# A change to a kernel

A Trainium2 kernel in raw Bass. Each change is traced through the code before it is run; then its result is given, and at the end why.

## The inputs

From the reference program:

~~~python
D_MODEL = 1024
BATCH = 1
SEQ = 512
DEPTH = 2
CHUNK = 64
Q_BLOCK = 128
RMS_EPS = 1e-6
ROPE_BASE = 10000.0
RET_HEADS = 8
RET_QK_DIM = D_MODEL // RET_HEADS
RET_V_DIM = 2 * RET_QK_DIM
RET_QK_WIDTH = RET_HEADS * RET_QK_DIM
RET_WIDTH = RET_HEADS * RET_V_DIM
RET_IN = 2 * RET_QK_WIDTH + 2 * RET_WIDTH
MLA_HEADS = 8
MLA_NOPE = 128
MLA_ROPE = 64
MLA_V = 128
MLA_WIDTH = MLA_HEADS * MLA_V
Q_LORA = 384
KV_LORA = 256
MLA_IN = Q_LORA + MLA_WIDTH
N_A_LAYERS = DEPTH // 2
N_B_LAYERS = DEPTH - N_A_LAYERS
CONV_WIDTH = 3
N_HEADS = 8
HEAD_DIM = D_MODEL // (2 * N_HEADS)
V_HEAD_DIM = 2 * HEAD_DIM
QK_WIDTH = N_HEADS * 2 * HEAD_DIM
V_WIDTH = N_HEADS * V_HEAD_DIM
D_FF = ((8 * D_MODEL // 3 + 127) // 128) * 128
PLE_DIM = 256
N_BUCKETS = 32
MAX_DISTANCE = 128
EPS = 1e-6
_drawn_inputs = setup_inputs
def setup_inputs(seed=0):
    out = dict(first_inputs(seed))
    for name, value in second_inputs(seed + 1).items():
        if name != "x":
            out[name + "_2"] = value
    return out
def setup_inputs(seed=0):
    import zlib
    import numpy as np
    out = dict(_drawn_inputs(seed))
    spreads = {}
    factors = {'g_q_lat': 3.591,
     'g_post_b': 3.555,
     'g_pre_ple_2': 19.901,
     'g_post_mix_2': 3.103,
     'g_post_ffn_2': 3.372,
     'g_post_ple_2': 3.399,
     'g_kv_2': 3.153,
     'g_subln_2': 4.283}
    for name, (base, spread) in spreads.items():
        noise = np.random.default_rng([zlib.crc32(name.encode()), seed]).standard_normal(out[name].shape)
        drawn = base * np.exp(spread * noise) if base else spread * noise
        out[name] = __import__('jax').numpy.asarray(drawn.astype(out[name].dtype))
    for name, factor in factors.items():
        out[name] = (out[name] * factor).astype(out[name].dtype)
    return out
~~~

## The kernel

This version passes the check below. Parts that the changes do not touch are left out, as marked.

~~~python
import math
import numpy as np
import concourse.bass as bass
from concourse import mybir
F32 = mybir.dt.float32
F32R = mybir.dt.float32r
I32 = mybir.dt.int32
ALU = mybir.AluOpType
ACT = mybir.ActivationFunctionType
AXX = mybir.AxisListType.X
P = 128
KD = 8
# ... lines 13 to 24 left out
D0 = 8192
# ... lines 26 to 35 left out
def rope_q(h):
    return tuple(192 * (h + i // 32 % 2) + 128 + 32 * (i // 64) + i % 32 for i in range(128))
def nope_q(h):
    return tuple(range(192 * h, 192 * h + 128))
# ... lines 40 to 110 left out
def weight_order():
    out = []
    def tile(name, c, K):
        out.extend((name, k, c) for k in range(K))
# ... lines 115 to 141 left out
    for h in range(1, 8):
        tile("w_in_a", h, KD)
        tile("w_in_a", h + 8, KD)
        pair("w_in_a", (16 + 2 * h, 17 + 2 * h), KD)
        tile("w_in_a", 32 + 2 * h, KD)
# ... lines 147 to 161 stand in the diff
            if h < 7:
                tile("w_uq", rope_q(h + 1), 3)
        if h < 7:
            tile("w_uk", h + 1, 2)
            tile("w_uq", nope_q(h + 1), 3)
# ... lines 167 to 199 left out
BLOCK = {b: i for i, b in enumerate(ORDER) if b is not None}
# ... lines 201 to 205 left out
class Counts:
    def __init__(self):
        self.value, self.n, self.handles = {}, {}, None
    def begin(self, handles):
        self.n, self.handles = {}, handles
    def tick(self, sem, *events, by=1):
        self.n[sem] = self.n.get(sem, 0) + by
        if self.handles is None:
            for e in events:
                self.value[e] = (sem, self.n[sem])
            return None, by
        return self.handles[sem], by
    def at(self, *event):
        if self.handles is None:
            return None, 1
        sem, n = self.value[event]
        return self.handles[sem], n
# ... lines 223 to 228 left out
class Slot:
    def __init__(self, ap):
        self.ap, self.tenant = ap, None
class Ring:
    def __init__(self, slots):
        self.slots, self.n = list(slots), 0
    def next(self):
        b = self.slots[self.n % len(self.slots)]
        self.n += 1
        return b
class Net:
# ... lines 240 to 242 left out
        self.tick, self.at = self.c.tick, self.c.at
        self.alloc()
        self.place, self.prior, self.smalls, self.smn, self.nheld = {}, {}, {}, 0, 0
        self.y_tenants = {}
        self.plan()
    def alloc(self):
# ... lines 249 to 254 left out
        self.FR = sb("FR", 8192 + 23040, F32R)
        self.MK = self.FR[:, D0 + 22528:D0 + 22784]
        self.X = sb("X", 4096, F32)
        self.R = sb("R", 512, F32)[:, :]
        self.R2 = sb("R2", 512, F32)[:, :]
# ... lines 260 to 268 left out
        self.acc = sb("acc", 512, F32)
        self.bank = [Slot(ctx.enter_context(nc.psum_tensor(f"pb{i}", [P, 512], F32))[:, :]) for i in range(8)]
        self.tmps = [Slot(self.T[:, 512 * i:512 * i + 512]) for i in range(6)]
        self.Y = [self.FD[:, 512 * m:512 * m + 512] for m in range(8)]
        self.y_slots = [Slot(y) for y in self.Y]
        fr, fd = self.fr, self.fd
        self.ret_qk = [fr(D0 + 512 * i, 512) for i in range(4)]
        self.ret_v = fr(D0 + 2048, 2048)
        self.ret_s = fr(D0 + 4096, 2560)
        self.ret_z = fr(D0 + 6656, 16384)
        self.ret_tab = fd(0, 1024)
        self.ret_dec = [fd(1024 + 512 * i, 512) for i in range(2)]
        self.ret_gate = [fd(2048 + 512 * i, 512) for i in range(4)]
        self.ret_on = fd(4096, 1024)
        self.gn = self.keep[:, 8:24]
        self.lat_k = [fr(D0 + 1024 * i, 1024) for i in range(2)]
        self.lat_v = [fr(D0 + 2048 + 2048 * i, 2048) for i in range(2)]
        self.lat_qn = [fr(D0 + 6144 + 1024 * i, 1024) for i in range(2)]
        self.lat_ckv, self.lat_cq, self.lat_kr = fr(D0 + 8192, 2048), fr(D0 + 10240, 3072), fr(D0 + 13312, 2048)
        self.lat_qr = [fr(D0 + 15360 + 1024 * i, 1024) for i in range(2)]
        self.lat_pt = fr(D0 + 17408, 4096)
        self.lat_z = fr(0, 8192)
        self.lat_gate = [fd(512 * i, 512) for i in range(8)]
        self.lat_tab = fd(4096, 1024)
        self.mix_e = fr(D0, 8192)
        self.onehot, self.rb = self.FD[0:33, 4096:4736], self.FD[0:33, 4736:4744]
        self.ffn_at = {"ffn0": [D0 + 512 * i for i in range(2 * NF)],
                       "ffn1": [512 * i for i in range(16)] + [D0 + 512 * i for i in range(12)]
                       + [D0 + 14336 + 512 * i for i in range(16)]}
        self.kept = [fd(4096, 512), fd(4608, 512), self.R2]
        self.dif_qz = fr(0, 8192)
        self.dif_pt = fr(D0, 4096)
        self.dif_k = [fr(D0 + 4096 + 1024 * i, 1024) for i in range(2)]
        self.dif_v = [fr(XAT["dif"] + 2048 * i, 2048) for i in range(2)]
# ... lines 303 to 305 left out
    def fr(self, o, n):
        return self.FR[:, o:o + n]
# ... lines 308 to 311 left out
    def xin(self, at):
        if at == "steps":
            return lambda part, k: self.fr(D0 + 1024 * k + 512 * part, 512)
        return lambda part, k: self.fr(at + part * 4096 + 512 * k, 512)
# ... lines 316 to 319 left out
        if key not in self.smalls:
# ... lines 321 to 326 left out
        if key not in self.smalls:
# ... lines 328 to 330 left out
    def seat(self, slot, *key):
        self.place[key], self.prior[key] = slot.ap, slot.tenant
        slot.tenant = key
# ... lines 334 to 360 left out
        tmp = self.tmp
# ... lines 362 to 384 left out
    def plan_ret(self):
        self.tmp = Ring(self.tmps)
        tmp, seat, bank = self.tmp, self.seat, self.bank
        pr, sr = Ring(bank[0:3]), Ring(bank[3:5])
# ... lines 389 to 400 left out
        for h in range(8):
# ... lines 402 to 413 left out
            if h < 7:
                for p in range(2):
                    seat(pr.next(), "ret", "v", h + 1, p)
                for e in range(2):
                    seat(pr.next(), "ret", "g", h + 1, e)
                    seat(tmp.next(), "t", "ret", "g", h + 1, e)
        self.ring = Ring(bank[0:6])
        self.plan_out("ret", self.ring, lambda: turn(7))
    def plan_lat(self):
        tmp, seat, bank = self.tmp, self.seat, self.bank
        self.plan_entry("lat")
        seat(tmp.next(), "t", "lat", "mask")
        for m in range(2):
            seat(tmp.next(), "t", "lat", "kv", m)
# ... lines 428 to 431 left out
        for m in range(3):
            seat(tmp.next(), "t", "lat", "cq", m)
        pr = Ring([bank[6]] + [self.ring.next() for _ in range(6)] + [bank[7]])
        for m in range(8):
            seat(pr.next(), "lat", "g", m)
            if m == 1:
# ... lines 438 to 454 stand in the diff
                seat(tm.next(), "t", "lat", x, h)
        def head(what, h):
            seat(pr.next(), "lat", what, h)
            seat(tm.next(), "t", "lat", what, h)
        def value(h):
            for p in range(2):
                seat(pr.next(), "lat", "v", h, p)
        def scores(h, i):
            seat(srg.next(), "lat", "s", h, i)
            seat(probs.next(), "t", "lat", "s", h, i)
        def turn(h, i):
            seat(ptr.next(), "lat", "t", h, i)
# ... lines 467 to 476 stand in the diff
            if after and not even:
                rope(h + 1)
            elif after:
                head("k", h + 1)
            if h:
# ... lines 482 to 492 left out
            if h and even:
                value(h)
# ... lines 495 to 504 left out
        seat = self.seat
        self.ring = pr = Ring(self.bank[0:6])
        self.plan_entry("mix")
        own, self.tmp = self.tmp, Ring(self.tmps + self.y_slots)
# ... lines 509 to 518 left out
        self.tmp = own
        self.y_tenants["mix"] = [y.tenant for y in self.y_slots]
        self.plan_out("mix", pr)
    def plan_ffn(self, s, L):
        seat, pr = self.seat, self.ring
        self.plan_entry(s)
        own, self.tmp = self.tmp, Ring(self.tmps + self.y_slots)
        tmp = self.tmp
# ... lines 527 to 541 left out
        self.tmp = own
        self.y_tenants[s] = [y.tenant for y in self.y_slots]
        self.plan_out(s, pr)
    def plan_ple(self, s):
        seat, pr = self.seat, self.ring
# ... lines 547 to 572 left out
    def plan_dif(self):
        seat, bank = self.seat, self.late_banks + self.bank[6:8]
# ... lines 575 to 579 left out
        pr, srg, ptr = Ring(bank[0:2]), Ring(bank[2:5]), Ring(bank[5:7])
        self.extra = [Slot(self.fd(4096, 512)), Slot(self.fd(4608, 512)), Slot(self.R2), Slot(self.acc[:, :])]
        own, self.tmp = self.tmp, Ring(self.tmps + self.extra)
        tmp = self.tmp
        def key(h):
            seat(pr.next(), "dif", "k", h)
            seat(tmp.next(), "t", "dif", "k", h)
        def value(c, p):
            seat(pr.next(), "dif", "v", c, p)
# ... lines 589 to 608 left out
        for h in range(8):
# ... lines 610 to 614 left out
            if h == 7:
                seat(bank[1], "dif", "o", 0)
                pr = Ring(bank[0:1])
# ... lines 618 to 637 left out
        self.tmp = own
# ... lines 639 to 656 left out
    def hi_to(self, act, block):
        while self.n_hi <= min(block // UNIT + AHEAD, NUNITS - 1):
            u = self.n_hi
            src, hi, _ = self.unit(u)
            if u == 0:
                hi, src = hi[:, 512:1024], src[:, 512:1024]
            act.wait_ge(*self.at("load", u))
            if u >= RING:
                act.wait_ge(*self.at("unit", u - RING))
            act.activation(hi, src, ACT.Copy).then_inc(*self.tick("w_hi", ("w_hi", u)))
            self.n_hi += 1
    def lo_to(self, dve, block):
        while self.n_lo <= min(block // UNIT + AHEAD, NUNITS - 1):
            u = self.n_lo
            src, hi, lo = self.unit(u)
            if u == 0:
                src, hi, lo = [x[:, 512:1024] for x in (src, hi, lo)]
            dve.wait_ge(*self.at("w_hi", u))
            dve.tensor_tensor(lo, src, hi.bitcast(F32), ALU.subtract).then_inc(*self.tick("w_lo", ("w_lo", u)))
            self.n_lo += 1
# ... lines 677 to 691 left out
    def pe_tile(self, pe, key, name, c, K, xin, ready=None, between=None):
        for w in self.freed(*key):
            pe.wait_ge(*w)
        for k in range(K):
# ... lines 696 to 699 left out
            done = [("pe", *key)] if k == K - 1 else []
            m.then_inc(*self.tick("pe_proj", ("unit", u), *done))
            if between and k in between:
                between[k]()
    def pe_wide(self, pe, s, sets, keys, K, ready, between, first=0):
        for k in range(first, K):
            for n, (name, c, xin) in enumerate(sets):
# ... lines 707 to 714 left out
                done = [("pe", *keys[n])] if k == K - 1 else []
                m.then_inc(*self.tick("pe_proj", ("unit", u), *done))
            if k in between:
                between[k]()
    def pe_natural(self, pe, s, h, name, cs, K, xin, ready=None, halves=range(2), between=None):
        for p in halves:
            for w in self.freed(s, "v", h, p):
                pe.wait_ge(*w)
            for t in (2 * p, 2 * p + 1):
                sl = slice(128 * t, 128 * t + 128)
                out = self.place[s, "v", h, p][:, 256 * (t % 2):256 * (t % 2) + 256]
                for k in range(K):
# ... lines 727 to 731 left out
                    done = [("pe", s, "v", h, p)] if k == K - 1 and t % 2 else []
                    m.then_inc(*self.tick("pe_proj", ("unit", u), *done))
# ... lines 734 to 755 left out
    def pe_sums(self, pe, key, ready, more=(), p=None):
# ... lines 757 to 770 left out
    def pe_spread(self, pe, key, p=None):
# ... lines 772 to 778 left out
        m.then_inc(*self.tick("pe_spread", ("spread", *key)))
    def act_spread(self, act, key, to):
        act.wait_ge(*self.at("spread", *key))
        act.activation(to, self.place["spread", *key], ACT.Copy).then_inc(
            *self.tick("r_copy", ("r", *key), ("free", "spread", *key)))
    def dve_rms(self, dve, key, D, out_scale=1.0, p=None):
# ... lines 785 to 792 left out
    def dve_rsqrt(self, dve, key, a, y, done, out_scale=1.0):
# ... lines 794 to 819 left out
    def dve_scaled(self, dve, s, k, p):
        name, base, _, _ = POST[s]
        t, b = self.place["t", s, "z", k], BEFORE[s]
        key, first = (s, "post", p), 8 - SPLIT[b]
        if k == 0:
            dve.wait_ge(*self.at("spread", *key))
# ... lines 826 to 835 left out
        dve.scalar_tensor_tensor(out=part(t, p), in0=part(self.Y[k], p), scalar=self.col(name, base + k),
                                 in1=part(self.place["spread", *key], p), op0=ALU.mult, op1=ALU.mult).then_inc(
            *self.tick("scaled", ("scaled", s, k, p), *read))
    def dve_added(self, dve, s, k, p=None, made=None):
        q = () if p is None else (p,)
        dve.wait_ge(*self.at("scaled", s, k, *(q or made or ())))
        done = [("x", s, k), ("free", "t", s, "z", k)] if p != 0 else []
        dve.tensor_tensor(part(self.xt(k), p), part(self.xt(k), p), part(self.place["t", s, "z", k], p),
                          ALU.add).then_inc(*self.tick("added", ("x", s, k, *q), *done))
    def act_rounded(self, act, s, k, p=None):
        q = () if p is None else (p,)
        for g, (name, base, at) in enumerate(GAINS[s]):
# ... lines 848 to 852 left out
    def act_square(self, act, s, k):
        act.wait_ge(*self.at("x", s, k))
        if k == 0:
            act.activation(self.acc[:, :], self.xt(k), ACT.Square).then_inc(*self.tick("sq", ("acc", s, "x", 0)))
# ... lines 857 to 860 left out
    def dve_square(self, dve, s, k):
        dve.wait_ge(*self.at("sq", s, k))
        dve.wait_ge(*self.at("acc", s, "x", k - 1))
        dve.tensor_tensor(self.acc[:, :], self.acc[:, :], self.place["t", s, "sq", k], ALU.add).then_inc(
# ... lines 865 to 867 left out
        for g, (name, base, at) in enumerate(GAINS[s]):
# ... lines 869 to 994 left out
    def pe_out_end(self, pe, s, first, xin):
        name, K = OUT[s]
        after = [t for t in BEFORE if BEFORE[t] == s][0]
# ... lines 998 to 1000 left out
        for p in range(2):
            for m in halved:
# ... lines 1003 to 1005 left out
                for k in range(K):
# ... lines 1007 to 1009 left out
                    done = ([("pe", *key)] if k == K - 1 else []) + ([("pe", s, "o", 7)] if (p, m, k) == (1, 7, K - 1)
                                                                     else [])
                    i.then_inc(*self.tick("pe_proj", ("unit", u), *done))
# ... lines 1013 to 1016 left out
    def pe_out_steps(self, pe, s, steps, xin, ready):
        name, K = OUT[s]
        for k, m in steps:
# ... lines 1020 to 1026 left out
            done = [("pe", *key)] if k == K - 1 else []
            i.then_inc(*self.tick("pe_proj", ("unit", u), *done))
    def act_out(self, act, s, between, waits):
# ... lines 1030 to 1034 left out
        self.act_kept(act, s, waits)
    def act_kept(self, act, s, waits):
        name, K = OUT[s]
        for w in waits:
            act.wait_ge(*self.at(*w))
        for m in range(8):
            if m >= 4:
                self.hi_to(act, BLOCK[name, K - 1, m] if m < 7 else self.out_lead(s))
            self.act_keep(act, s, m, None if m < 8 - SPLIT[s] else 0)
        self.hi_to(act, BLOCK[name, K - 1, 7])
    def act_keep(self, act, s, m, p=None):
# ... lines 1046 to 1048 left out
        if m == 0:
            act.activation(self.acc[:, :], b, ACT.Square).then_inc(*self.tick("osq", ("acc", s, "y", 0)))
# ... lines 1051 to 1068 left out
    def pool_out(self, pool, s):
        for m in range(1, 7):
            halved = s in SPLIT and m >= 8 - SPLIT[s]
            for p in (range(1 if (s, m) == ("ple1", 6) else 2) if halved else (None,)):
                pool.wait_ge(*self.at("osq", s, m, *(() if p is None else (p,))))
                pool.wait_ge(*self.at("acc", s, "y", m - 1))
                done = [("acc", s, "y", m)] if p is None else []
                done += [("acc", s, "y", m, x) for x in range(2) if p in (None, x)]
                done += [("free", "t", s, "osq", m)] if p != 0 else []
                acc = part(self.acc[:, :], p)
                pool.tensor_tensor(acc, acc, part(self.place["t", s, "osq", m], p), ALU.add).then_inc(
                    *self.tick("acc", *done))
# ... lines 1081 to 1083 left out
    def dve_rope(self, dve, t, key, bank, tab, tabw):
        A, B = self.place["t", t, "A", *key], self.place["t", t, "B", *key]
# ... lines 1086 to 1091 left out
        C, Sn = tab[:, 0:512], tab[:, 512:1024]
        dve.tensor_tensor(A, b, C, ALU.mult)
        dve.tensor_tensor(B[64:128, :], b[0:64, :], Sn[0:64, :], ALU.mult)
        dve.tensor_tensor(B[0:64, :], b[64:128, :], Sn[64:128, :], ALU.mult).then_inc(
            *self.tick("rope_mul", ("rope_mul", t, *key), ("free", *bank)))
    def pool_rope(self, pool, t, key):
        A, B = self.place["t", t, "A", *key], self.place["t", t, "B", *key]
# ... lines 1099 to 1109 stand in the diff
        dve.wait_ge(*self.at(*r))
        if reuse:
            dve.wait_ge(*self.at(*reuse))
        dve.tensor_tensor(g, self.place[bank], self.R, ALU.mult).then_inc(
            *self.tick("gate_in", ("gate_in", s, *key), ("free", *bank)))
        if not later:
            self.dve_gate_out(dve, s, key, g)
    def dve_gate_out(self, dve, s, key, g):
        t = ("t", s, "tanh", *key) if s == "lat" else ("t", s, "g", *key)
        dve.wait_ge(*self.at("tanh", s, *key))
        dve.scalar_tensor_tensor(out=g, in0=self.place[t], scalar=1.0, in1=g, op0=ALU.add, op1=ALU.mult).then_inc(
            *self.tick("gate", ("gate", s, *key), ("free", *t)))
# ... lines 1122 to 1194 left out
    def act_ret(self, act):
        qk, S, Z = self.ret_qk, self.ret_s, self.ret_z
        def qk_out(h, n):
            act.wait_ge(*self.at("rope", "ret", h, n))
# ... lines 1199 to 1214 left out
        def turn(h):
            for e in range(2):
                k = 2 * h + e
                act.wait_ge(*self.at("gated", k))
# ... lines 1219 to 1267 left out
    def dve_ret(self, dve):
        S, Z = self.ret_s, self.ret_z
# ... lines 1270 to 1273 left out
        def gate(h, e, later=False):
# ... lines 1275 to 1316 left out
        def turn(h):
            for e in range(2):
                k, key = 2 * h + e, ("ret", "t", h, e)
                dve.wait_ge(*self.at("pe", *key))
                dve.wait_ge(*self.at("gate", "ret", h, e))
# ... lines 1322 to 1325 left out
                dve.scalar_tensor_tensor(out=self.place["t", "ret", "t", h, e], in0=self.place[key],
                                         scalar=self.gn[:, k:k + 1], in1=self.ret_gate_of(h, e), op0=ALU.mult,
                                         op1=ALU.mult).then_inc(*self.tick("gated", ("gated", k), ("free", *key)))
# ... lines 1329 to 1378 left out
        qk, S, Z = self.ret_qk, self.ret_s, self.ret_z
# ... lines 1380 to 1409 left out
    def sp_ret(self, sp):
        sp.dma_start(self.ret_tab, self.ins["rope_a"][:, :]).then_inc(*self.tick("tables_in", ("tab_in", "ret"), by=16))
# ... lines 1412 to 1440 left out
    def pe_lat(self, pe):
        xin_b, kin, qin = self.xin("steps"), self.lat_in(self.lat_ckv, 2), self.lat_in(self.lat_cq, 3)
        def rope(h):
            self.pe_tile(pe, ("lat", "r", h), "w_uq", rope_q(h), 3, qin, lambda k: ("cq", k))
        def key(h):
            self.pe_tile(pe, ("lat", "k", h), "w_uk", h, 2, kin, lambda k: ("ckv", k))
        def query(h):
            self.pe_tile(pe, ("lat", "q", h), "w_uq", nope_q(h), 3, qin, lambda k: ("cq", k))
        def value(h):
            self.pe_natural(pe, "lat", h, "w_uv", (h, h + 1), 2, kin, lambda k: ("ckv", k))
# ... lines 1451 to 1477 left out
        def values(h):
            v, pt, b = self.lat_v[h // 2 % 2], self.lat_pt, self.place["lat", "pv", h]
# ... lines 1480 to 1490 left out
        def out(group):
            self.pe_out_steps(pe, "lat", LAT_OUT[group], self.lat_zin, lambda k: ("lat_z", k))
        def gate(m):
            self.pe_tile(pe, ("lat", "g", m), "w_in_b", 3 + m, KD, xin_b)
        self.pe_entry(pe, "lat")
        for m in range(8):
# ... lines 1497 to 1511 stand in the diff
            scores(h, 0)
            if after and not even:
                rope(h + 1)
            elif after:
                key(h + 1)
# ... lines 1517 to 1523 left out
            elif not after:
                out("head 7, b")
            scores(h, 2)
            if after:
                query(h + 1)
# ... lines 1529 to 1549 left out
    def act_lat(self, act):
# ... lines 1551 to 1555 left out
        def rope(h):
            self.hi_to(act, BLOCK["w_uq", 2, rope_q(h)])
            q = self.lat_qr[h // 2 % 2]
            act.wait_ge(*self.at("rope", "lat", h))
            if h >= 4:
                act.wait_ge(*self.at("pe", "lat", "s", h - 3, 3))
            act.activation(q[:, 0:512], self.place["t", "lat", "A", h], ACT.Copy).then_inc(
                *self.tick("qr_hi", ("qr_hi", h // 2)))
        def head(what, h, buf):
            act.wait_ge(*self.at("head", what, h))
            if h >= 2:
                act.wait_ge(*self.at("pe", "lat", "s", h - 2, 3))
            act.activation(buf[h % 2][:, 0:512], self.place["t", "lat", what, h], ACT.Copy).then_inc(
                *self.tick("head_hi", ("head_hi", what, h)))
        def key(h):
            self.hi_to(act, BLOCK["w_uk", 1, h])
            head("k", h, self.lat_k)
        def query(h):
            head("q", h, self.lat_qn)
        def value(h):
            self.act_natural(act, "lat", h, self.lat_vdst(h), ("lat", "kv"), ("pe", "lat", "pv", h - 2) if h else None)
            self.hi_to(act, BLOCK["w_uv", 1, h + 1])
# ... lines 1578 to 1597 left out
        def values(h):
            act.wait_ge(*self.at("gated", "lat", h))
            if h == 0:
                act.wait_ge(*self.at("pe", "lat", "g", 7))
            act.activation(self.lat_z[:, 512 * h:512 * h + 512], self.place["t", "lat", "pv", h], ACT.Copy).then_inc(
# ... lines 1603 to 1611 left out
        for m in range(2):
            c = ("t", "lat", "kv", m)
            act.wait_ge(*self.at("latent", "kv", m))
            if m == 0:
                act.activation(self.acc[:, :], self.place[c], ACT.Square).then_inc(*self.tick("sq", ("acc", "kv", 0)))
# ... lines 1617 to 1621 left out
            scaled("g_kv_lat", m, self.place[c], self.lat_ckv[:, 512 * m:512 * m + 512], ("latent", "kv", m), "kv")
        self.hi_to(act, BLOCK["w_in_b", KD - 1, 3])
        for par in range(2):
            act.wait_ge(*self.at("rope", "lat", "kr"))
            act.activation(self.lat_kr[:, 1024 * par:1024 * par + 512], self.place["t", "lat", "A", "kr"], ACT.Copy,
                           scale=self.masks[:, par:par + 1]).then_inc(*self.tick("lat_hi", ("lat_hi", "kr", par)))
        self.hi_to(act, BLOCK["w_in_b", KD - 1, 4])
        for m in range(3):
            scaled("g_q_lat", m, self.place["t", "lat", "cq", m], self.lat_cq[:, 512 * m:512 * m + 512],
                   ("latent", "cq", m), "cq")
        for m in range(8):
            self.hi_to(act, BLOCK["w_in_b", KD - 1, 3 + m])
            if m == 1:
                act.wait_ge(*self.at("sums", "lat", "kv"))
                for i in range(3):
                    c = self.place["t", "lat", "cq", i]
                    act.wait_ge(*self.at("cq", i))
                    if i == 0:
                        act.activation(self.acc[:, :], c, ACT.Square).then_inc(
                            *self.tick("sq", ("acc", "cq", 0), ("free", "t", "lat", "cq", 0)))
                    else:
                        for w in self.freed("t", "lat", "cqsq", i):
# ... lines 1644 to 1659 stand in the diff
            scores(h, 0)
            if after and even:
                key(h + 1)
            if h:
                turn(h - 1, 3)
            if after and not even:
                rope(h + 1)
# ... lines 1667 to 1673 left out
            if after:
                query(h + 1)
            scores(h, 3)
            if after:
                self.hi_to(act, BLOCK["w_uq", 2, nope_q(h + 1)])
# ... lines 1679 to 1685 left out
            if h and even:
                value(h)
            turn(h, 2)
        out("turn")
        turn(7, 3)
        out("values")
# ... lines 1692 to 1698 stand in the diff
            dve.wait_ge(*self.at("lat_hi", what, m))
            dve.scalar_tensor_tensor(out=lo, in0=src, scalar=self.col(name, m), in1=hi.bitcast(F32), op0=ALU.mult,
                                     op1=ALU.subtract).then_inc(*self.tick("lat_lo", *done))
        def latent(what, m, bank):
            t = ("t", "lat", what, m)
# ... lines 1704 to 1707 left out
            dve.tensor_tensor(self.place[t], self.place[bank], self.R, ALU.mult).then_inc(
                *self.tick("latent", ("latent", what, m), ("free", *bank)))
        def rope(h):
            self.lo_to(dve, BLOCK["w_uq", 2, rope_q(h)])
            self.dve_rope(dve, "lat", (h,), ("lat", "r", h), tab, ("tables", "lat", 1))
        def head(what, h, R, r):
            t, b = ("t", "lat", what, h), ("lat", what, h)
            dve.wait_ge(*self.at("pe", *b))
            dve.wait_ge(*self.at(*r))
            for w in self.freed(*t):
                dve.wait_ge(*w)
            dve.tensor_tensor(self.place[t], self.place[b], R, ALU.mult).then_inc(
                *self.tick("head", ("head", what, h), ("free", *b)))
        def key(h):
# ... lines 1722 to 1728 stand in the diff
        def scores(h, i):
            mx, nm = self.small(("mx", h, i), 1), self.small(("nm", h, i), 1)
            self.small(("rs", "lat", h, i), 1)
            dve.wait_ge(*self.at("pe", "lat", "s", h, i))
            dve.tensor_reduce(mx, self.place["lat", "s", h, i][:, 0:128 * (i + 1)], AXX, ALU.max).then_inc(
# ... lines 1734 to 1745 left out
        def values(h):
            t, b = ("t", "lat", "pv", h), ("lat", "pv", h)
            dve.wait_ge(*self.at("pe", *b))
            dve.wait_ge(*self.at("gate", "lat", h))
# ... lines 1750 to 1762 left out
        self.lo_to(dve, BLOCK["w_in_b", KD - 1, 3])
        self.dve_tables(dve, tab, ("tab_in", "lat", 0), ("r", "lat", "pre"), ("tables", "lat", 0))
        self.dve_rope(dve, "lat", ("kr",), ("lat", "w", 2), tab, ("tables", "lat", 0))
        for par in range(2):
            o = 1024 * par
            hi, lo = self.lat_kr[:, o:o + 512], self.lat_kr[:, o + 512:o + 1024]
            done = [("kr", par)] + ([("free", "t", "lat", "A", "kr")] if par else [])
            dve.wait_ge(*self.at("lat_hi", "kr", par))
            dve.scalar_tensor_tensor(out=lo, in0=self.place["t", "lat", "A", "kr"], scalar=self.masks[:, par:par + 1],
                                     in1=hi.bitcast(F32), op0=ALU.mult, op1=ALU.subtract).then_inc(
                *self.tick("lat_lo", *done))
        self.lo_to(dve, BLOCK["w_in_b", KD - 1, 4])
        for m in range(3):
            latent("cq", m, ("lat", "w", 3 + m))
        for m in range(3):
            scaled("g_q_lat", m, self.place["t", "lat", "cq", m], self.lat_cq[:, 512 * m:512 * m + 512],
                   self.lat_cq[:, 1536 + 512 * m:2048 + 512 * m], "cq", ("cq", m))
        for m in range(8):
            self.lo_to(dve, BLOCK["w_in_b", KD - 1, 3 + m])
            self.dve_gate(dve, "lat", (m,), ("lat", "g", m), self.lat_gate[m], ("r", "lat", "pre"),
                          ("y_read", "lat") if m == 0 else None)
            if m == 1:
# ... lines 1785 to 1796 stand in the diff
            scores(h, 0)
            if after and even:
                key(h + 1)
            invert(h, 0)
            if after and not even:
                rope(h + 1)
# ... lines 1803 to 1810 left out
            if after:
                query(h + 1)
# ... lines 1813 to 1832 left out
    def pool_lat(self, pool):
        def rope(h):
            self.pool_rope(pool, "lat", (h,))
            q, A = self.lat_qr[h // 2 % 2], ("t", "lat", "A", h)
            pool.wait_ge(*self.at("qr_hi", h // 2))
            pool.tensor_tensor(q[:, 512:1024], self.place[A], q[:, 0:512].bitcast(F32), ALU.subtract).then_inc(
                *self.tick("qr_lo", ("qr", h // 2), ("free", *A)))
        def head(what, h, buf):
            o, t = buf[h % 2], ("t", "lat", what, h)
            pool.wait_ge(*self.at("head_hi", what, h))
            pool.tensor_tensor(o[:, 512:1024], self.place[t], o[:, 0:512].bitcast(F32), ALU.subtract).then_inc(
                *self.tick("head_lo", (what, h), ("free", *t)))
        def values(h):
            t = ("t", "lat", "pv", h)
            pool.wait_ge(*self.at("z_hi", "lat", h))
            pool.tensor_tensor(self.lat_z[:, 4096 + 512 * h:4608 + 512 * h], self.place[t],
                               self.lat_z[:, 512 * h:512 * h + 512].bitcast(F32), ALU.subtract).then_inc(
                *self.tick("z_lo", ("lat_z", h), ("free", *t)))
        def add(what, i, tmp):
            pool.wait_ge(*self.at("sq", what, i))
            pool.wait_ge(*self.at("acc", what, i - 1))
            pool.tensor_tensor(self.acc[:, :], self.acc[:, :], self.place[tmp], ALU.add).then_inc(
                *self.tick("acc", ("acc", what, i), ("free", *tmp)))
        add("kv", 1, ("t", "lat", "kvsq", 1))
# ... lines 1857 to 1865 stand in the diff
                rope(h + 1)
            if after:
                head("k", h + 1, self.lat_k)
                head("q", h + 1, self.lat_qn)
            if h:
                values(h - 1)
        values(7)
        self.pool_out(pool, "lat")
    def sp_lat(self, sp):
        def tables(n):
            sp.dma_start(self.lat_tab, self.ins["rope_b"][:, :]).then_inc(
                *self.tick("tables_in", ("tab_in", "lat", n), by=16))
        sp.wait_ge(*self.at("pe", "ret", "o", 7))
        tables(0)
# ... lines 1880 to 1885 left out
        tables(1)
# ... lines 1887 to 1893 left out
    def act_tap(self, act, u, o, w, after, done):
# ... lines 1895 to 1897 left out
        act.activation(self.place[o], self.place[u], ACT.Copy, scale=w).then_inc(*self.tick("tap", done))
    def dve_taps(self, dve, u, o, w, after, done):
        u, o = self.place[u], self.place[o]
        dve.wait_ge(*self.at(*after))
        dve.scalar_tensor_tensor(out=o[:, 1:512], in0=u[:, 0:511], scalar=w[1], in1=o[:, 1:512], op0=ALU.mult,
                                 op1=ALU.add).then_inc(*self.tick("taps", (*done[0], "one")))
        dve.wait_ge(*self.at(*done[0], "one"))
        dve.scalar_tensor_tensor(out=o[:, 2:512], in0=u[:, 0:510], scalar=w[0], in1=o[:, 2:512], op0=ALU.mult,
                                 op1=ALU.add).then_inc(*self.tick("taps", *done))
# ... lines 1907 to 1916 left out
        def tile(m, i):
            self.pe_tile(pe, ("mix", "p", m, i), "w_sc_in_2", (8 + m, 16 + m, m)[i], KD, xin)
# ... lines 1919 to 1951 left out
    def dve_mix(self, dve):
        def front(m):
# ... lines 1954 to 1960 left out
            dve.tensor_tensor(self.place[a], self.place[b[0]], self.R2, ALU.mult).then_inc(
# ... lines 1962 to 1965 left out
            dve.tensor_tensor(self.place[g], self.place[b[2]], self.R, ALU.mult).then_inc(
# ... lines 1967 to 1980 left out
        dve.tensor_tensor(self.R2, self.R, self.R, ALU.mult).then_inc(*self.tick("r_squared", ("r_squared",)))
# ... lines 1982 to 1999 left out
    def sp_mix(self, sp):
        scr = self.ins["scr"]
        sp.wait_ge(*self.at("gated", "lat", 7))
# ... lines 2003 to 2005 left out
        for m in range(8):
            if m >= 2:
                self.load_to(sp, BLOCK["w_sc_in_2", KD - 1, m])
            for n in self.mix_rows(m):
                for i in range(2):
                    sp.wait_ge(*self.at("bias_row", i))
                    done = (), (("bias_out", i), ("free", "t", "mix", "bias", i))
                    sp.dma_start(bass.AP(scr.tensor, 16 * n * (TW + 1) + 320 * i,
                                         [[P * (TW + 1), 8], [TW + 1, 16], [1, 320]]),
                                 self.place["t", "mix", "bias", i][0:8, 0:320].unsqueeze(1).broadcast_to([8, 16, 320])
                                 ).then_inc(*self.tick(f"bias_out{i}", *done[n == 7], by=16))
# ... lines 2017 to 2032 left out
    def act_ffn(self, act, s, L):
        down, at = OUT[s][0], self.p_at(f"ple{L}")[0]
# ... lines 2035 to 2057 left out
        for k in range(2):
            act.wait_ge(*self.at("p_in", L, k))
            act.wait_ge(*self.at("pe", s, "up", NF - 1, 1))
            act.activation(self.fr(at[0] + 512 * k, 512), self.place["t", s, "p", k], ACT.Copy).then_inc(
                *self.tick("p_hi", ("p_hi", L, k)))
        self.act_out(act, s, {}, [("free", *t) for t in self.y_tenants[s]])
    def dve_ffn(self, dve, s, L):
        down, at = OUT[s][0], self.p_at(f"ple{L}")[0]
        def front(m):
            for i in range(2):
# ... lines 2068 to 2072 left out
                dve.tensor_tensor(self.place[u], self.place[b], self.R, ALU.mult).then_inc(
# ... lines 2074 to 2098 left out
        for k in range(2):
            dve.wait_ge(*self.at("p_hi", L, k))
            dve.tensor_tensor(self.fr(at[1] + 512 * k, 512), self.place["t", s, "p", k],
                              self.fr(at[0] + 512 * k, 512).bitcast(F32), ALU.subtract).then_inc(
# ... lines 2103 to 2126 left out
    def pe_ple(self, pe, s, L):
        name, after = f"w_ple_proj_2_{L}", "dif" if L == 0 else "end"
# ... lines 2129 to 2147 left out
        def gate(m, p, between=None):
# ... lines 2149 to 2201 left out
    def ple_square(self, act, s, m, p=None):
        q = () if p is None else (p,)
        act.wait_ge(*self.at("y_kept", s, m, *q))
        if m == 0:
            act.activation(self.acc[:, :], self.Y[m], ACT.Square).then_inc(*self.tick("osq", ("acc", s, "y", 0)))
# ... lines 2207 to 2216 left out
    def ple_gate_in(self, dve, s, m, p=None):
# ... lines 2218 to 2226 left out
        dve.tensor_tensor(part(self.place[t], p), part(self.place[b], p), part(self.R, p), ALU.mult).then_inc(
            *self.tick("gate_in", ("gate_in", s, m, *q), ("free", *b)))
    def ple_product(self, dve, s, m, p=None):
# ... lines 2230 to 2232 left out
        if m < 3:
            b = self.kept[m]
            dve.wait_ge(*self.at("kept", s, m))
            done = [("kept_read", s, m)]
        else:
            b = self.place[s, "proj", m, *q]
            dve.wait_ge(*self.at("pe", s, "proj", m, *q))
            done = [("free", s, "proj", m, *q)]
# ... lines 2241 to 2291 left out
    def pe_dif(self, pe):
        QZ, pt, xin = self.dif_qz, self.dif_pt, self.xin(XAT["dif"])
        def key(h):
            self.pe_tile(pe, ("dif", "k", h), "w_kv_2", h, KD, self.dif_xkv, (lambda k: ("xkv", k)) if h == 0 else None,
                         h and {1: lambda: scores(h - 1, 1), 3: lambda: h >= 3 and finish(h - 3),
                                4: lambda: scores(h - 1, 2)})
        def value(c, halves, between=None):
            self.pe_natural(pe, "dif", c, "w_kv_2", (8 + 2 * c, 9 + 2 * c), KD, self.dif_xkv, None, halves, between)
# ... lines 2300 to 2356 left out
        def query(m):
            for k in range(KD):
                if k == 0:
                    for w in self.freed("dif", "q", m):
                        pe.wait_ge(*w)
                wh, wl, u = self.weights(pe, "w_q_2", k, m)
                i = self.mm(pe, self.place["dif", "q", m], [(wh, xin(0, k)), (wh, xin(1, k)), (wl, xin(0, k))], k == 0,
                            k == KD - 1)
                done = [("pe", "dif", "q", m)] if k == KD - 1 else []
                i.then_inc(*self.tick("pe_proj", ("unit", u), *done))
# ... lines 2367 to 2409 left out
    def act_dif(self, act):
# ... lines 2411 to 2414 left out
        def query(h):
            act.wait_ge(*self.at("q_in", h))
            act.activation(QZ[:, 1024 * h:1024 * h + 512], self.place["t", "dif", "q", h], ACT.Copy).then_inc(
                *self.tick("q_hi", ("q_hi", h)))
        def key(h):
            if h >= 3:
                rounded(h - 3)
            if h % 2 == 0:
                self.hi_to(act, BLOCK["w_kv_2", KD - 1, h])
                if h:
                    self.hi_to(act, BLOCK["w_kv_2", 3, 9 + h])
            act.wait_ge(*self.at("dif_kin", h))
            if h >= 2:
                act.wait_ge(*self.at("pe", "dif", "s", h - 2, 3, 1))
            act.activation(self.dif_k[h % 2][:, 0:512], self.place["t", "dif", "k", h], ACT.Copy).then_inc(
                *self.tick("k_hi", ("k_hi", h)))
        def value(c, halves):
            self.act_natural(act, "dif", c, self.dif_vdst(c), ("dif", "pre"),
                             ("pe", "dif", "pv", 2 * c - 3) if c >= 2 else None, halves)
# ... lines 2434 to 2516 left out
    def dve_dif(self, dve):
        TB, R = self.dif_tb, self.R
# ... lines 2519 to 2523 left out
        def query(h):
            t, b = ("t", "dif", "q", h), ("dif", "w", h) if h < 6 else ("dif", "q", h)
            dve.wait_ge(*self.at("pe", *b))
            dve.wait_ge(*self.at("r", "dif", "pre"))
            for w in self.freed(*t):
                dve.wait_ge(*w)
            dve.tensor_tensor(self.place[t], self.place[b], R, ALU.mult).then_inc(
                *self.tick("q_in", ("q_in", h), ("free", *b)))
        def key(h):
            if h % 2 == 0:
                self.lo_to(dve, BLOCK["w_kv_2", KD - 1, h])
            t, b = ("t", "dif", "k", h), ("dif", "k", h)
            dve.wait_ge(*self.at("pe", *b))
            for w in self.freed(*t):
                dve.wait_ge(*w)
            dve.tensor_tensor(self.place[t], self.place[b], R, ALU.mult).then_inc(
                *self.tick("dif_kin", ("dif_kin", h), ("free", *b)))
        def value(c, halves):
            self.dve_natural(dve, "dif", c, self.dif_vdst(c), ("dif", "pre"), halves)
# ... lines 2543 to 2558 left out
        def combine(h, a):
# ... lines 2560 to 2569 left out
            for i in (a, a + 1):
                t0, t1 = [self.dif_s(h, i, p) for p in range(2)]
                done = [("free", *self.dif_row(h, i, 1))] if i >= 2 else []
                dve.scalar_tensor_tensor(out=t0, in0=t1, scalar=w[:, i:i + 1], in1=t0, op0=ALU.mult,
                                         op1=ALU.add).then_inc(*self.tick("probs", ("probs", "dif", h, i), *done))
# ... lines 2575 to 2682 left out
        def key(h):
            t, o = ("t", "dif", "k", h), self.dif_k[h % 2]
            pool.wait_ge(*self.at("k_hi", h))
            pool.tensor_tensor(o[:, 512:1024], self.place[t], o[:, 0:512].bitcast(F32), ALU.subtract).then_inc(
                *self.tick("k_lo", ("dif_k", h), ("free", *t)))
# ... lines 2688 to 2922 left out
    for n, at in COLS.items():
# ... lines 2924 to 2939 left out
    shapes.update(ws=(NUNITS * 128, 128 * UNIT), cols=(128, NCOL), xT=(1024, 512), pT=(512, 512), rb=(33, 8),
                  lam=(1, 256))
# ... lines 2942 to 2950 left out
~~~

## The check

Each version is built for the chip and then run in the instruction-level simulator with its race detector on. The run must end, and the outputs must be finite and agree with the reference within bounds. A version can fail by a data race, a semaphore race, a deadlock, NaN or inf, wrong values, a read of memory that it has not written, or a refusal by the build. The simulator fills memory that was never written with NaN and refuses most reads of bytes that still belong to an earlier tile.

## Change 1, to the kernel above

~~~diff
--- before.py
+++ after.py
@@ -147,15 +147,17 @@
         tile("w_in_a", 33 + 2 * h, KD)
     out_proj("ret")
     wide(WIDE["lat"])
-    for m in range(8):
+    for m in range(6):
+        tile("w_in_b", 3 + m, KD)
+    tile("w_uq", rope_q(0), 3)
+    tile("w_uq", nope_q(0), 3)
+    tile("w_uk", 0, 2)
+    for m in (6, 7):
         tile("w_in_b", 3 + m, KD)
     def value_pair(h):
         if len(out) % 2:
             out.append(None)
         pair("w_uv", (h, h + 1), 2)
-    tile("w_uq", rope_q(0), 3)
-    tile("w_uq", nope_q(0), 3)
-    tile("w_uk", 0, 2)
     value_pair(0)
     for h in range(8):
         if h % 2:
@@ -438,17 +440,21 @@
                 seat(pr.next(), "sums", "lat", "kv")
                 for i in (1, 2):
                     seat(tmp.next(), "t", "lat", "cqsq", i)
-            elif m == 3:
+            elif m == 4:
                 seat(pr.next(), "spread", "lat", "kv")
-            elif m == 4:
                 seat(pr.next(), "sums", "lat", "cq")
-            elif m == 6:
-                seat(bank[6], "spread", "lat", "cq")
             seat(tmp.next(), "t", "lat", "tanh", m)
+            if m == 5:
+                for x in "rqk":
+                    seat(pr.next(), "lat", x, 0)
+                seat(pr.next(), "spread", "lat", "cq")
+                for x in "kABq":
+                    seat(tmp.next(), "t", "lat", x, 0)
+        for p in range(2):
+            seat(pr.next(), "lat", "v", 0, p)
         pr, srg, ptr = Ring(bank[0:2]), Ring(bank[2:5]), Ring(bank[5:7])
         probs = Ring(self.tmps[0:4])
-        self.squares = Slot(self.acc[:, :])
-        tm = Ring(self.tmps[4:6] + [self.squares])
+        tm = Ring(self.tmps[4:6] + [Slot(self.R)])
         def rope(h):
             seat(pr.next(), "lat", "r", h)
             for x in "AB":
@@ -467,10 +473,6 @@
         def values(h):
             seat(bank[7], "lat", "pv", h)
             seat(tm.next(), "t", "lat", "pv", h)
-        rope(0)
-        head("q", 0)
-        head("k", 0)
-        value(0)
         for h in range(8):
             after, even = h < 7, h % 2 == 0
             scores(h, 0)
@@ -1099,11 +1101,12 @@
         pool.wait_ge(*self.at("rope_mul", t, *key))
         pool.tensor_tensor(A, A, B, ALU.add).then_inc(
             *self.tick("rope", ("rope", t, *key), ("free", "t", t, "B", *key)))
-    def dve_tables(self, dve, tab, loaded, r, done):
+    def dve_tables(self, dve, tab, loaded, r, done, R=None):
+        R = self.R if R is None else R
         for w in (loaded, r):
             dve.wait_ge(*self.at(*w))
-        dve.tensor_tensor(tab[:, 0:512], tab[:, 0:512], self.R, ALU.mult)
-        dve.tensor_tensor(tab[:, 512:1024], tab[:, 512:1024], self.R, ALU.mult).then_inc(
+        dve.tensor_tensor(tab[:, 0:512], tab[:, 0:512], R, ALU.mult)
+        dve.tensor_tensor(tab[:, 512:1024], tab[:, 512:1024], R, ALU.mult).then_inc(
             *self.tick("tables_scaled", done))
     def dve_gate(self, dve, s, key, bank, g, r, reuse=None, later=False):
         dve.wait_ge(*self.at("pe", *bank))
@@ -1497,15 +1500,14 @@
             gate(m)
             if m == 1:
                 self.pe_sums(pe, ("lat", "kv"), ("acc", "kv", 1))
-            elif m == 3:
+            elif m == 4:
                 self.pe_spread(pe, ("lat", "kv"))
-            elif m == 4:
                 self.pe_sums(pe, ("lat", "cq"), ("acc", "cq", 2))
-            elif m == 6:
+            elif m == 5:
+                rope(0)
+                query(0)
+                key(0)
                 self.pe_spread(pe, ("lat", "cq"))
-        rope(0)
-        query(0)
-        key(0)
         value(0)
         for h in range(8):
             after, even = h < 7, h % 2 == 0
@@ -1644,16 +1646,15 @@
                             act.wait_ge(*w)
                         act.activation(self.place["t", "lat", "cqsq", i], c, ACT.Square).then_inc(
                             *self.tick("sq", ("sq", "cq", i), ("free", "t", "lat", "cq", i)))
-            elif m == 3:
+            elif m == 4:
                 self.act_spread(act, ("lat", "kv"), self.R2)
             self.act_gate(act, "lat", (m,), self.lat_gate[m])
-        act.wait_ge(*self.at("gate", "lat", 7))
-        self.act_spread(act, ("lat", "cq"), self.R)
+            if m == 5:
+                self.act_spread(act, ("lat", "cq"), self.acc[:, :])
+                head("k", 0, self.lat_k)
+                rope(0)
+                query(0)
         act.wait_ge(*self.at("pe", "lat", "g", 7))
-        rope(0)
-        query(0)
-        self.hi_to(act, BLOCK["w_uq", 2, nope_q(0)])
-        key(0)
         value(0)
         for h in range(8):
             after, even = h < 7, h % 2 == 0
@@ -1692,7 +1693,7 @@
         values(7)
         out("gated")
         out("last")
-        self.act_kept(act, "lat", [("gated", "lat", 7), ("free", *self.squares.tenant)])
+        self.act_kept(act, "lat", [("gated", "lat", 7), ("head", "q", 7)])
     def dve_lat(self, dve):
         tab = self.lat_tab
         def scaled(name, m, src, hi, lo, what, *done):
@@ -1722,7 +1723,7 @@
             self.lo_to(dve, BLOCK["w_uk", 1, h])
             head("k", h, self.R2, ("r", "lat", "kv"))
         def query(h):
-            head("q", h, self.R, ("r", "lat", "cq"))
+            head("q", h, self.acc[:, :], ("r", "lat", "cq"))
         def value(h):
             self.dve_natural(dve, "lat", h, self.lat_vdst(h), ("lat", "kv"))
             self.lo_to(dve, BLOCK["w_uv", 1, h + 1])
@@ -1785,12 +1786,11 @@
                 self.dve_rms(dve, ("lat", "kv"), 256)
             elif m == 4:
                 self.dve_rms(dve, ("lat", "cq"), 384)
-        self.dve_tables(dve, tab, ("tab_in", "lat", 1), ("r", "lat", "cq"), ("tables", "lat", 1))
-        dve.wait_ge(*self.at("y", "lat", "cq"))
-        rope(0)
-        query(0)
-        self.lo_to(dve, BLOCK["w_uq", 2, nope_q(0)])
-        key(0)
+            elif m == 5:
+                head("k", 0, self.R2, ("r", "lat", "kv"))
+                self.dve_tables(dve, tab, ("tab_in", "lat", 1), ("r", "lat", "cq"), ("tables", "lat", 1), self.acc[:, :])
+                rope(0)
+                query(0)
         value(0)
         for h in range(8):
             after, even = h < 7, h % 2 == 0
@@ -1857,9 +1857,9 @@
         self.pool_rope(pool, "lat", ("kr",))
         for i in (1, 2):
             add("cq", i, ("t", "lat", "cqsq", i))
+        head("k", 0, self.lat_k)
         rope(0)
         head("q", 0, self.lat_qn)
-        head("k", 0, self.lat_k)
         for h in range(8):
             after, even = h < 7, h % 2 == 0
             if after and not even:
~~~

### Trace

1. The hunks, in order.
 - `weight_order`: gates 0..5, then rope_q(0), nope_q(0), `w_uk` 0, then gates 6, 7, then `value_pair(0)`.
 - `plan_lat`: sums and spread banks are reseated. Head 0 is seated at m == 5 from the 8-bank `pr` and from `tmp`. v 0 is seated after the loop. `tm`'s third slot becomes `Slot(self.R)` instead of acc.
 - `dve_tables`: optional R operand.
 - `pe_lat`: spread kv moves to m == 4, before sums cq. Head 0 and spread cq move to m == 5.
 - `act_lat`: spread kv is copied to R2 at m == 4. Spread cq is copied to acc at m == 5, followed by head k, rope and query. The wait on gate 7 and two `hi_to` calls go.
 - `act_kept`: waits on ("head","q",7).
 - `dve_lat`: query multiplies by acc. Head 0 runs at m == 5. The wait on ("y","lat","cq") goes.
 - `pool_lat`: head k precedes rope 0.

2. PE order against `weight_order`. PE consumes gates 0..5, rope(0), query(0), key(0), gates 6, 7, value(0). The list gives the same sequence. The padding in `value_pair` depends on `len(out) % 2`; the block count before it is unchanged, so parity and later blocks are unchanged. This closes.

3. Bank ring. `pr = Ring([bank[6]] + six ring slots + [bank[7]])`; call its slots s0..s7. Seats: g0 s0, g1 s1, sums kv s2, g2 s3, g3 s4, g4 s5, spread kv s6, sums cq s7, g5 s0, r s1, q s2, k s3 and spread cq s4. The loop `for x in "rqk"` seats them in PE's order. Then g6 s5, g7 s6, v0 s7, v1 s0. PE's g5 waits for g0's free; r waits for g1's gate_in; q waits for sums kv to be read by `dve_rms`; k waits for g2; spread cq waits for g3; g6 for g4; g7 for spread kv, freed by `act_spread`. v(0,0) waits for sums cq, freed in `dve_rms` at m == 4; v(0,1) for g5. Every predecessor is consumed earlier. Does the order of PE's m == 4 cause a wait on something later? Spread kv needs rms kv, issued by DVE at m == 1. That holds.

4. Handover to later rings: bank[0:2], bank[2:5], bank[5:7]. Tenants live on the Slot objects, so `prior` follows through `seat`. Scores 0 waits for whichever of g, r or q is there, each freed by DVE before scores. bank[7] is s7, whose tenant is v 0 0, freed by `dve_natural`, and its `done` frees the same key as in later heads. This closes.

5. Temporaries. `tmp` has six slots in the passing ring. The order from cqsq on: tanh 0, then cqsq1, cqsq2, with the exact seat order "sums, cqsq, then tanh 1", tanh 2..5, then k, A, B, q, tanh 6, tanh 7. With tanh0 at slot j: cqsq1 j+1, cqsq2 j+2, tanh1 j+3, tanh2 j+4, tanh3 j+5, tanh4 j, tanh5 j+1, k j+2, A j+3, B j+4, q j+5, tanh6 j, tanh7 j+1. k on cqsq2's slot is the first item; DVE waits through `freed` in `head`. A and B wait on tanh1 and tanh2, q on tanh3, all freed by earlier DVE gates. Tanh6 waits tanh4. No cycle: cqsq2 is freed by Pool's add before Pool's `head("k", 0)`.

6. After the loop `probs = Ring(self.tmps[0:4])` and `tm = Ring(self.tmps[4:6] + [Slot(self.R)])`. The first tenants there are priors such as k, A, B, q or tanh6/7. Each is freed by Pool or DVE. Scores(0, 0) writes probs by ACT after waiting for `freed`; Pool's head 0 needs `qr_hi`, `head_hi`, already issued by ACT. No cycle shows.

7. Who reads R once `Slot(self.R)` has a new, empty tenant? R held the "r","lat","pre" statistic, read by every `dve_gate` through `self.place[bank], self.R`. Gate 7 runs on DVE before value(0) and head 1. Is the writer into R another engine? `tm` order: head 1 (h=0 is even, `after`): k 1, q 1 come through `head`, written by DVE `tensor_tensor(self.place[t], ...)`; A and B are written by DVE rope; pv by DVE. The first write to R is thus on DVE, behind gate 7's read on the same queue. Gate 7's `dve_gate_out` makes DVE wait for ("tanh","lat",7), which ACT issues only after waiting for gate 7's `gate_in`, so DVE knows that read of R complete before its first write there. This closes.

8. Is `Slot(self.R)` a valid slice? `self.R = sb(...)[:, :]` is an AP; `B[64:128, :]` works on it. `self.acc[:, :]` is passed for multiplication, also fine.

9. R after lat: the out projection's post statistic is spread to a place or to PSUM (`dve_scaled` reads `spread`). The next r is written to R by `plan_entry`/act for mix ("r","mix","pre"). Last tm tenant on R: is it read by then? The mix statistic depends on x after lat's output, which depends on `lat_z` of all heads, whose `z_lo` is Pool's last read. All tm tenants (k, q, A, B, pv) end before the last z. Ordered by data.

10. acc. Question: is acc free when ACT writes the cq statistic? acc is accumulated by Pool for cq, last `("acc","cq",2)`; PE `pe_sums` for cq reads it after that wait. ACT's `act_spread` waits for ("spread","lat","cq"), which comes from `pe_spread`, behind rms of sums, behind PE's read. Pool's add is before PE's read. So the write is ordered.

11. acc readers: `dve_tables` waits ("r","lat","cq"); `query` waits ("r","lat","cq"). Does anyone write acc between? Next writer is `act_kept` m == 0, which now waits ("head","q",7), DVE's last reader of acc; `dve_tables` is before. No tm tenant uses acc now. The removed wait on squares' tenant goes with the slot. `act_keep` writes acc at m == 0 only after those. Does `("head","q",7)` exist? `head` ticks ("head", what, h), with h = 7 from query(6+1). Yes.

12. R2: written by `act_spread` kv at m == 4 in ACT, previously m == 3. Its readers, `head("k")` at DVE m == 5, wait ("r","lat","kv"). `dve_natural` and `act_natural` take ("lat","kv") as transposed scalars, seen in omitted lines.

13. `dve_tables` overwrites tab: `kr` rope reads came before; sp `tables(1)` is issued after omitted waits. Its waits presumably name kr's rope_mul; Pool and ACT do not read tab. DVE waits ("tab_in","lat",1) at m == 5. That DMA would be a cycle only if sp waited for something after g5; `load_to` calls of the printed type may stand before it in the omitted lines 1880 to 1885.

14. ("y","lat","cq") removal. `dve_rms` writes y for PE's spread; DVE waited for it only in relation to a DVE event, and `r` lies downstream of it through spread. Covered by ("r","lat","cq").

15. Weights: hi/lo. PE's rope(0) needs `w_hi`/`w_lo` of its units. DVE `rope(0)` calls `lo_to(BLOCK rope_q(0))`; but DVE now calls `head("k", 0)` first, which waits ("pe","lat","k",0). PE's key(0) needs `w_uk` units split by then. The last call before is `lo_to(BLOCK["w_in_b", 7, 3+5])`, reaching block//UNIT + AHEAD. Head 0 adds 3 + 3 + 2 = 8 blocks after gate 5. Gates are 8 blocks each, and gate to gate the same step is required: at gate m DVE splits to unit(gate m)+AHEAD before waiting on gate m. The omitted UNIT and AHEAD decide whether 8 blocks are covered. `unit(u)` shows halves `[:, 512:1024]`, `ws` is 128*UNIT wide and `value_pair` pads to 2, so UNIT is likely 8 (1024/128). Then 8 blocks are one unit, covered if AHEAD >= 1.

16. The same for ACT: `act_spread` cq waits on PE, which runs rope, query, key first, after ACT's `hi_to(gate 5)`. One unit ahead suffices. With AHEAD at 1 the next unit is split in both queues. The ring reuse wait `unit u - RING` refers to earlier units. Then DVE m == 6 begins with `lo_to(gate 6)`. ACT rope(0) and query are after key; `hi_to(rope_q(0))` finds it done. Nothing loses its splitting.

17. ACT order at m == 5: spread cq, head k, rope, query. DVE: head k, tables (needs r cq), rope, query. Pool: k, rope, q. DVE head k needs only R2. ACT head k waits DVE. ACT rope waits Pool's rope, which waits DVE's rope_mul. Pool's k waits ACT's head_hi. Consistent, no cycle.

18. Buffer overwrite: lat_k, lat_qn and `lat_qr` at D0 + 0, + 6144 and + 15360 are now written before gates 6, 7 finish. `xin("steps")` for the gates reads `fr(D0 + 1024*k + 512*part)`, k 0..7: D0 to D0 + 8192. lat_k[0] = D0..D0+1024 is k = 0's x. Gates 6 and 7 read `xin_b(part, 0)` at D0. ACT's `head("k", 0)` writes `buf[0][:, 0:512]` = D0..D0+512 with only ("head","k",0) waited; for h = 0 the `h >= 2` wait is skipped. The removed order: `act.wait_ge(*self.at("pe", "lat", "g", 7))` stood before rope(0); it now stands after head 0.

19. Does anything else hold it? PE runs gates 6, 7 after spread cq, while ACT's head k follows it at once. lat_qn[0] at D0 + 6144 covers k = 6 as well. ACT gate 6 runs after query(0), so nothing orders PE's gate 6 and 7 reads of D0 with ACT's write or Pool's write of D0 + 512. PE's gate 6 waits only for banks and weights. This is an unordered write against a read.

20. Forecast. The schedules, rings, acc and R hold up; the overlap of `lat_k[0]` and `lat_qn[0]` with the gates' input at D0..D0+8192 does not. If PE runs late, gates 6 and 7 also get wrong numbers, but the race detector should meet the unordered pair first. Expected failure: a data race.

Verdict before the run: it fails with a data race (chance of passing: 4 in 100).

### Result

The version failed with a data race.

~~~text
RaceCondition: Single-core race (core 0)
WRITE(FR) without proper synchronization with prior op READ(FR) which is PE instruction #2781, but this WRITE is only synchronized with PE instructions through #2778.
Prior Instruction I-12593 :  PE Matmult out=[dt.float32@pb1_set:[[512, 128], [1, 512]]] in=[dt.float32r@FR_set+8192:[[31232, 128], [1, 512]], dt.float32r@WL_set+1024:[[4096, 128], [1, 128]]] start_tensor_calc=False stop_tensor_calc=False tile_size=(128, 128) tile_position=(0, 0)  update:S[s_pe_proj]++1
Current Instruction I-1519 : ACT Activation wait:S[s_head]>=1 out=[dt.float32r@FR_set+8192:[[31232, 128], [1, 512]]] in=[dt.float32@T_set+2048:[[3072, 128], [1, 512]], 0, 1, 0] func=ActivationFunctionType.Copy  update:S[s_head_hi]++1
~~~

## Trying a fix

Steps 18 and 19 found it. ACT's `head_hi` write at FR+8192 is `lat_k[0]`; PE #2781 reads that address for gate 6 into pb1, while ACT is ordered only through #2778. `lat_k[0]` and `lat_qn[0]` writes need gate 7's wait; Pool's order must follow.

~~~diff
--- before.py
+++ after.py
@@ -1652,8 +1652,8 @@
             if m == 5:
                 self.act_spread(act, ("lat", "cq"), self.acc[:, :])
-                head("k", 0, self.lat_k)
                 rope(0)
-                query(0)
         act.wait_ge(*self.at("pe", "lat", "g", 7))
+        head("k", 0, self.lat_k)
+        query(0)
         value(0)
         for h in range(8):
@@ -1858,6 +1858,6 @@
         for i in (1, 2):
             add("cq", i, ("t", "lat", "cqsq", i))
+        rope(0)
         head("k", 0, self.lat_k)
-        rope(0)
         head("q", 0, self.lat_qn)
         for h in range(8):
~~~

Both high halves now follow gate 7, and Pool's low halves follow `head_hi`. `lat_qr[0]` lies above the gates' input, so `rope(0)` stays early. Pool must run it first, or ACT and Pool would wait on each other. The k and q temporaries live longer, but no gate needs their slots. Left-out waits before `tables(1)` and the reuse of R and acc remain risks that the race may have hidden. Chance of passing: 77 in 100.

The patched version passed the check.

The pass confirms that the two moves together remove the race in the simulator; the patched version was not run on a chip. It cures the fault: ACT writes `lat_k[0]` and `lat_qn[0]` behind gate 7, and Pool's low halves follow. It gives up the overlap of those splits with gates 6 and 7, while PE, DVE and `rope(0)` stay early. No run tested the Pool hunk alone. That the matmul is gate 6's is inferred from issue order.

## Why change 1 failed

The deciding rule is that a write needs ordering after every earlier read of the same bytes. The Trainium skill's architecture page agrees: the engines run in parallel, and unsynchronised access to one memory is a real hazard. Before the change, `act.wait_ge(*self.at("pe", "lat", "g", 7))` stood ahead of all of ACT's head 0 writes. A chip could feed key data into gates 6 and 7. That is not run.

The trace in hindsight. The forecast was right, by the real cause. Step 18 decided it with the overlap at `D0` and the moved wait; step 19 found no order left.

Step 12's "seen in omitted lines" has no support: those bodies are not printed, so how the kv factor is read there is unknown. Step 9's "written to R by `plan_entry`/act" is a guess. Steps 4, 6, 13, 14 and 15 also rested on unprinted lines: what `dve_natural` frees, the probability write, the waits before `tables(1)`, what `dve_rms` marks with `y`, and UNIT and AHEAD.

The failing run stopped at the race, but ACT had already passed the cq spread, so PE had the split weights for head 0. The patched version keeps the bank and temporary rings, R as a slot, acc as the cq factor and the early `dve_tables`, so the doubts on those close for the simulator. Step 17's orders for ACT and Pool were changed together, since Pool's key split would otherwise hold back the rope that ACT needs.

To carry over. When a change moves writes ahead of a wait, compare the bytes of every buffer written early with the bytes that the work behind that wait may still read, since the old wait may have guarded an overlap. Where they overlap, some other order must put the write after the read.
